# A change to a kernel

A Trainium2 kernel in Tile. Each change is traced through the code before it is run; then its result is given, and at the end why.

## The inputs

From the reference program:

~~~python
D_MODEL = 1024
BATCH = 1
SEQ = 256
DEPTH = 2
GRID_W = 64
CTX_LEN = 256
MLSTM_HEADS = 4
MLSTM_HEAD_DIM = D_MODEL // MLSTM_HEADS
D_MLSTM = MLSTM_HEADS * MLSTM_HEAD_DIM
MLSTM_CHUNK = 64
QK_CONV = 5
N_GATES = 2 * 2 * MLSTM_HEADS
FOURIER_GROUPS = 4
D_FOURIER = D_MODEL
FOURIER_GROUP_DIM = D_FOURIER // FOURIER_GROUPS
D_CONV = D_MODEL
DW_KERNEL = 31
D_FF = 2816
N_BRANCH = 3
D_BRANCH = D_MODEL
ALPHA = (2 * DEPTH) ** 0.25
BETA = (8 * DEPTH) ** -0.25
LN_EPS = 1e-5
IN_SIZES = (D_MLSTM, D_MLSTM, D_MLSTM, N_GATES, D_MLSTM, D_FOURIER, D_CONV, D_CONV, N_BRANCH * D_MODEL)
N_IN = sum(IN_SIZES)
N_QKVG = 3 * D_MLSTM + N_GATES
kernel_name = "hybrid_mlstm_fnet_conformer_prefix_dit"
_drawn_inputs = setup_inputs
def setup_inputs(seed: int = 0) -> dict:
    key = jax.random.key(seed)
    ks = jax.random.split(key, 24)
    nrm = lambda k, s: jax.random.normal(k, s, dtype=jnp.float32)
    i_bias = 0.1 * nrm(ks[10], (DEPTH, 2, 1, MLSTM_HEADS))
    f_bias = jnp.linspace(3.0, 6.0, MLSTM_HEADS, dtype=jnp.float32) + 0.1 * nrm(ks[11], (DEPTH, 2, 1, MLSTM_HEADS))
    return {
        "x": nrm(ks[0], (BATCH, SEQ, D_MODEL)),
        "c": nrm(ks[1], (BATCH, D_MODEL)),
        "ctx": nrm(ks[2], (BATCH, CTX_LEN, D_MODEL)),
        "c_ctx": nrm(ks[3], (D_MODEL,)),
        "w_ada": nrm(ks[4], (DEPTH, D_MODEL, 9 * D_MODEL)) * (0.5 * D_MODEL ** -0.5),
        "b_ada": 0.02 * nrm(ks[5], (DEPTH, 9 * D_MODEL)),
        "ln_g": 1.0 + 0.02 * nrm(ks[6], (DEPTH, 3, D_MODEL)),
        "ln_b": 0.02 * nrm(ks[7], (DEPTH, 3, D_MODEL)),
        "ffn_w1": nrm(ks[8], (DEPTH, 2, D_MODEL, D_FF)) * D_MODEL ** -0.5,
        "ffn_w3": nrm(ks[9], (DEPTH, 2, D_MODEL, D_FF)) * D_MODEL ** -0.5,
        "ffn_w2": nrm(ks[12], (DEPTH, 2, D_FF, D_MODEL)) * (D_FF ** -0.5 * BETA),
        "w_in": nrm(ks[13], (DEPTH, D_MODEL, N_IN)) * D_MODEL ** -0.5,
        "b_gates": jnp.concatenate([i_bias, f_bias], axis=2).reshape(DEPTH, N_GATES),
        "qk_conv_w": nrm(ks[14], (DEPTH, QK_CONV, 2 * D_MLSTM)) * QK_CONV ** -0.5,
        "mh_norm_g": 1.0 + 0.02 * nrm(ks[15], (DEPTH, D_MLSTM)),
        "dw_w": nrm(ks[16], (DEPTH, DW_KERNEL, D_CONV)) * DW_KERNEL ** -0.5,
        "dw_b": 0.02 * nrm(ks[17], (DEPTH, D_CONV)),
        "conv_norm_g": 1.0 + 0.02 * nrm(ks[18], (DEPTH, D_CONV)),
        "conv_norm_b": 0.02 * nrm(ks[19], (DEPTH, D_CONV)),
        "w_branch": nrm(ks[20], (DEPTH, N_BRANCH, D_BRANCH, D_MODEL)) * D_BRANCH ** -0.5,
        "w_out": nrm(ks[21], (DEPTH, D_MODEL, D_MODEL)) * (D_MODEL ** -0.5 * BETA),
    }
def setup_inputs(seed=0):
    import zlib
    import numpy as np
    out = dict(_drawn_inputs(seed))
    spreads = {}
    factors = {'ctx': 2.706,
     'c_ctx': 3.442,
     'b_ada': 5.534,
     'mh_norm_g': 49.999,
     'dw_b': 8.0,
     'conv_norm_g': 38.649,
     'conv_norm_b': 36.773}
    for name, (base, spread) in spreads.items():
        noise = np.random.default_rng([zlib.crc32(name.encode()), seed]).standard_normal(out[name].shape)
        drawn = base * np.exp(spread * noise) if base else spread * noise
        out[name] = jnp.asarray(drawn.astype(out[name].dtype))
    for name, factor in factors.items():
        out[name] = (out[name] * factor).astype(out[name].dtype)
    return out
~~~

## The kernel

This version passes the check below. Parts that the changes do not touch are left out, as marked.

~~~python
import math
from contextlib import ExitStack
import numpy as np
import concourse.bass as bass
from concourse import mybir
F32 = mybir.dt.float32
F32R = mybir.dt.float32r
AF = mybir.ActivationFunctionType
ALU = mybir.AluOpType
PSUM = bass.MemoryType.PSUM
L = 2
P = 128
D = 1024
KT = 8
TX = 256
NH = 4
DH = 256
FF = 2816
FT = 22
GROUPS = [range(0, 6), range(6, 14), range(14, 22)]
QKC = 5
DWC = 31
ALPHA = (2 * L) ** 0.25
EPS = 1e-5
GRID_W = 64
C_ADA = 0
C_LNG = 72
C_LNB = 96
C_QK = 120
C_MH = 200
C_DW = 208
C_DWB = 456
C_CNG = 464
C_CNB = 472
C_BG = 480
NPC = 481
T_Q, T_K, T_O, T_F, T_CV, T_CG, T_MG = 0, 8, 16, 24, 32, 40, 48
NST = 72
XR = slice(0, TX)
CR = slice(TX, 2 * TX)
def hybrid_kernel(tc, x, ctx, pos, cc, wada, pcol, w1, w3, w2a, w2b, wst, wv, wg, wbr, wout, dfc, dft, idn, lnrow, out):
    nc = tc.nc
    es = ExitStack()
    cst = es.enter_context(tc.tile_pool(name="cst", bufs=1))
    wp = es.enter_context(tc.tile_pool(name="wp", bufs=4))
    sp = es.enter_context(tc.tile_pool(name="sp", bufs=1))
    sm = es.enter_context(tc.tile_pool(name="sm", bufs=1))
    mmp = es.enter_context(tc.tile_pool(name="mmp", bufs=4, space=PSUM))
    atp = es.enter_context(tc.tile_pool(name="atp", bufs=4, space=PSUM))
    drp = es.enter_context(tc.tile_pool(name="drp", bufs=1, space=bass.MemoryType.DRAM))
    cnt = [0]
    def nm(s):
        cnt[0] += 1
        return f"{s}_{cnt[0]}"
    def slot(name, w=512, dt=F32):
        return sp.tile([P, 516], dt, tag="S", bufs=NS, name=nm(name))[:, :w]
    def pair(name, T):
        if T <= 256:
            t = slot(name, 512, F32R)
            return t[:, 0:T], t[:, 256:256 + T]
        return slot(name + "H", T, F32R), slot(name + "L", T, F32R)
    def aslot(name, w=512, dt=F32):
        return sp.tile([P, 516], dt, tag="A", bufs=NA, name=nm(name))[:, :w]
    def apair(name, T):
        if T <= 256:
            t = aslot(name, 512, F32R)
            return t[:, 0:T], t[:, 256:256 + T]
        return aslot(name + "H", T, F32R), aslot(name + "L", T, F32R)
    def own(name, bufs, w=512, full=512):
        return sp.tile([P, full], F32, tag=name, bufs=bufs, name=nm(name))[:, :w]
    def small(name, w, bufs=1):
        return sm.tile([P, w], F32, tag=name, bufs=bufs, name=nm(name))
    def bank(pool, name):
        return pool.tile([P, 512], F32, tag="ps", name=nm(name))
    act = nc.scalar.activation
    V = nc.vector
    PE = nc.tensor
    ident = cst.tile([P, P], F32, name="ident")
    nc.sync.dma_start(out=ident, in_=idn)
    sc = cst.tile([P, KT, 32], F32, name="sc")
    cct = cst.tile([P, KT, 2], F32, name="cct")
    nc.sync.dma_start(out=cct, in_=cc)
    pc = cst.tile([P, L, NPC], F32, name="pc")
    pw = aslot("pw", 272).rearrange("p (k c) -> p k c", k=4)
    onem = cst.tile([P, P], F32, name="onem")
    nc.gpsimd.memset(onem, 1.0 / D)
    ones = cst.tile([P, TX], F32, name="ones")
    nc.gpsimd.memset(ones, 1.0)
    mhalf = cst.tile([P, 8], F32, name="mhalf")
# ... lines 90 to 92 left out
    pick = cst.tile([P, 2, 32], F32, name="pick")
    nc.gpsimd.memset(pick, 0.0)
    for s in range(2):
        nc.gpsimd.memset(pick[:, s, s:s + 1], 1.0)
    RT = cst.tile([P, 512], F32, name="RT")
    RM = cst.tile([P, 512], F32, name="RM")
    RMh = cst.tile([P, 512], F32R, name="RMh")
    RMl = cst.tile([P, 512], F32R, name="RMl")
    identr = cst.tile([P, P], F32R, name="identr")
    V.tensor_copy(identr, ident)
    me = cst.tile([P, 2], F32, name="me")
    nc.gpsimd.memset(RT, 0.0)
    nc.gpsimd.memset(RM, 0.0)
    nc.gpsimd.memset(me, 0.0)
    ada = [cst.tile([P, 9, 2, KT], F32, name=f"ada{l}") for l in range(L)]
    mod = [cst.tile([P, 3, 2, 2, KT], F32, name=f"mod{l}") for l in range(L)]
    lng = cst.tile([P, L, 2, 24], F32, name="lng")
    qkw = cst.tile([P, L, 80], F32, name="qkw")
    dww = cst.tile([P, L, 256], F32, name="dww")
    mhg = cst.tile([P, L, KT], F32, name="mhg")
    def col(l, c):
        return pc[:, l, c:c + 1]
    def prep_params():
        for l in range(L):
            V.tensor_scalar(lng[:, l, 0, :], pc[:, l, C_LNG:C_LNG + 24], ALPHA, None, op0=ALU.mult)
            V.tensor_scalar(lng[:, l, 1, :], pc[:, l, C_LNB:C_LNB + 24], ALPHA, None, op0=ALU.mult)
            V.tensor_copy(qkw[:, l, 0:40], pc[:, l, C_QK:C_QK + 40])
            V.tensor_scalar(qkw[:, l, 40:80], pc[:, l, C_QK + 40:C_QK + 80], DH ** -0.5, None, op0=ALU.mult)
            V.tensor_scalar(dww[:, l, 0:248], pc[:, l, C_DW:C_DW + 248], 0.5, None, op0=ALU.mult)
            V.tensor_scalar(mhg[:, l, :], pc[:, l, C_MH:C_MH + 8], 0.5, None, op0=ALU.mult)
    queue = []
    busy = [False]
    def bg(n):
        if busy[0]:
            return
        busy[0] = True
        while n > 0 and queue:
            try:
                next(queue[0])
                n -= 1
            except StopIteration:
                queue.pop(0)
        busy[0] = False
    def flush():
        while queue:
            bg(1)
    rate = [0.0]
    debt = [0.0]
    def tick():
        debt[0] += rate[0]
        n = int(debt[0])
        debt[0] -= n
        bg(n)
    def wchunk(src, w=1024):
        tick()
        with tc.high_priority(offset=PRE):
            raw = wp.tile([P, 1024], F32, tag="raw", bufs=NR, name=nm("raw"))[:, :w]
            nc.sync.dma_start(out=raw, in_=src)
            hi = wp.tile([P, 1024], F32R, tag="hi", bufs=NW, name=nm("whi"))[:, :w]
            lo = wp.tile([P, 1024], F32R, tag="lo", bufs=NW, name=nm("wlo"))[:, :w]
            act(hi, raw, AF.Copy)
            V.tensor_tensor(lo, raw, hi.bitcast(F32), op=ALU.subtract)
        return hi, lo
    def split_into(h, l, src):
        act(h, src, AF.Copy)
        V.tensor_tensor(l, src, h.bitcast(F32), op=ALU.subtract)
    def mm3(ps, W, X, ks, cs, first=True, last=True):
        n = len(ks)
        for i, kt in enumerate(ks):
            wh = W[0][:, i * P:(i + 1) * P]
            wl = W[1][:, i * P:(i + 1) * P]
            xh, xl = X[kt][0][:, cs], X[kt][1][:, cs]
            PE.matmul(ps, wh, xh, start=first and i == 0, stop=False)
            PE.matmul(ps, wh, xl, start=False, stop=False)
            PE.matmul(ps, wl, xh, start=False, stop=last and i == n - 1)
    def proj(tiles, X, nk, T, halves):
        parts = [XR, CR] if halves and T == 512 else [slice(0, T)]
        for r in parts:
            for ps, W, *x_only in tiles:
                if r == XR or not any(x_only):
                    mm3(ps[:, r], W, X, range(nk), r)
    def streams(T):
        return [(0, XR)] if T == TX else [(0, XR), (1, CR)]
    def ada_job(l, v):
        for half in range(2):
            accs = [own("acc", 2) for _ in range(2)]
            for kt in range(0, KT, 2):
                raw = wp.tile([P, 1024], F32, tag="raw", bufs=NR, name=nm("araw"))
                nc.sync.dma_start(out=raw.rearrange("p (k c) -> p k c", k=2),
                                  in_=wada[l, kt * P:(kt + 2) * P, v * D + 512 * half:v * D + 512 * half + 512]
                                  .rearrange("(k p) c -> p k c", k=2))
                for k in range(2):
                    w = raw[:, 512 * k:512 * k + 512]
                    for s in range(2):
                        c = sc[:, kt + k, s:s + 1]
                        if kt + k == 0:
                            V.tensor_scalar(accs[s], w, c, None, op0=ALU.mult)
                        else:
                            V.scalar_tensor_tensor(accs[s], w, c, accs[s], op0=ALU.mult, op1=ALU.add)
                yield
            ps = bank(atp, "adaps")
            for s in range(2):
                for j in range(4):
                    PE.matmul(ps[32 * j:32 * j + 32, 0:P], pick[:, s, :], accs[s][:, j * P:(j + 1) * P],
                              start=s == 0, stop=s == 1)
            rows = own("adar", 1, 256, 256)[:, 0:P]
            act(rows, ps[:, 0:P], AF.Copy)
            pt = bank(atp, "adat")
            PE.transpose(pt[:, 0:P], rows, ident)
            view = pt[:, 0:P].rearrange("p (j q) -> p j q", j=4)
            c = C_ADA + 8 * v + 4 * half
            for s in range(2):
                V.tensor_tensor(ada[l][:, v, s, 4 * half:4 * half + 4], view[:, :, s], pc[:, l, c:c + 4], op=ALU.add)
            yield
        sub, kind = divmod(v, 3)
        if kind == 2 and sub != 1:
            V.tensor_scalar(ada[l][:, v, :, :], ada[l][:, v, :, :], 0.5, None, op0=ALU.mult)
        if kind == 1:
            for s in range(2):
                sh, scl = ada[l][:, v - 1, s, :], ada[l][:, v, s, :]
                A, B = mod[l][:, sub, 0, s, :], mod[l][:, sub, 1, s, :]
                pl, ps_ = (l, sub - 1) if sub else (l - 1, 2)
                g = pc[:, pl, C_LNG + 8 * ps_:C_LNG + 8 * ps_ + 8]
                b = pc[:, pl, C_LNB + 8 * ps_:C_LNB + 8 * ps_ + 8]
                V.scalar_tensor_tensor(A, scl, 1.0, g, op0=ALU.add, op1=ALU.mult)
                V.scalar_tensor_tensor(B, scl, 1.0, b, op0=ALU.add, op1=ALU.mult)
                V.tensor_tensor(B, B, sh, op=ALU.add)
    def modcol(l, sub, which, s, dt):
        return mod[l][:, sub, which, s, dt:dt + 1]
    def gatecol(l, sub, s, dt):
        return ada[l][:, 3 * sub + 2, s, dt:dt + 1]
    class Norm:
        def __init__(self):
            self.acc = {}
            self.rest = {0: [], 1: []}
        def add(self, s, y, late=False):
            if late:
                q = own("sq", 2, 256, 256)
                act(q, y, AF.Square)
                self.rest[s].append((y[:, 0:P], y[:, P:2 * P], q[:, 0:P], q[:, P:2 * P]))
                return
            if s not in self.acc:
                a = self.acc[s] = own("acc", 2)
                act(a[:, 256:512], y, AF.Square)
                V.tensor_copy(a[:, 0:256], y)
                return
            a = self.acc[s]
            q = own("sq", 2, 256, 256)
            act(q, y, AF.Square)
            V.tensor_tensor(a[:, 0:256], a[:, 0:256], y, op=ALU.add)
            V.tensor_tensor(a[:, 256:512], a[:, 256:512], q, op=ALU.add)
        def token_stats(self, s, pool=atp, center=None):
            ps = bank(pool, "lnps")
            for j in range(4):
                parts = [self.acc[s][:, j * P:(j + 1) * P]] + [t[j] for t in self.rest[s]]
                for n, a in enumerate(parts):
                    PE.matmul(ps[:, j:j + 1], a, onem[:, 0:1], start=n == 0, stop=n == len(parts) - 1)
            st = small("lnst", 4, 2)
            V.tensor_copy(st, ps[:, 0:4])
            red = small("lnred", 2, 2)
            V.scalar_tensor_tensor(red, st[:, 0:2], -1.0, st[:, 0:2], op0=ALU.mult, op1=ALU.mult)
            V.scalar_tensor_tensor(red, st[:, 2:4], EPS, red, op0=ALU.add, op1=ALU.add)
            rr = small("lnrr", 4, 2)
            nc.gpsimd.tensor_tensor(rr[:, 0:2], red, mhalf[:, 0:2], op=ALU.pow)
            if center:
                center(st)
            else:
                V.scalar_tensor_tensor(rr[:, 2:4], st[:, 0:2], -1.0, rr[:, 0:2], op0=ALU.mult, op1=ALU.mult)
            return rr
        def stats(self, s):
            rr = self.token_stats(s)
            pb = bank(atp, "lnb")
            for j in range(4):
                PE.matmul(pb[:, j * P:(j + 1) * P], rr[:, j:j + 1].to_broadcast([P, P]), ident, start=True, stop=True)
            bc = own("lnbc", 2)
            act(bc, pb, AF.Copy)
            return bc
    def norm_tile(bc, y):
        V.tensor_tensor(y, y, bc[:, 0:256], op=ALU.mult)
        V.tensor_tensor(y, y, bc[:, 256:512], op=ALU.add)
    def new_operand(T):
        return [pair("op", T) for _ in range(KT)]
    def modulate(src, U, dt, l, sub, s, r):
        u = own("u", 3, 256, 256)
        act(u, src, AF.Identity, scale=modcol(l, sub, 0, s, dt), bias=modcol(l, sub, 1, s, dt))
        split_into(U[dt][0][:, r], U[dt][1][:, r], u)
    def ln_close(bc, s, r, ys, nxt, U):
        for dt in range(KT):
            y = ys[dt][:, r]
            norm_tile(bc, y)
            modulate(y, U, dt, nxt[0], nxt[1], s, r)
    later = []
    def rescale(ys, l, j):
        for dt in range(KT):
            y = ys[dt]
            act(y, y, AF.Identity, scale=lng[:, l, 0, 8 * j + dt:8 * j + dt + 1],
                bias=lng[:, l, 1, 8 * j + dt:8 * j + dt + 1])
    def run_later():
        while later:
            later.pop(0)()
    class Output:
        def __init__(self):
            self.rows = []
            for n in range(4):
                t = aslot("lnrow")
                nc.sync.dma_start(out=t, in_=lnrow[:, n, :])
                self.rows.append(t)
            self.ps = [[bank(atp, "outps") for _ in range(2)] for _ in range(2)]
        def add(self, dt, y, g):
            c = dt % 4 * P
            yg = own("u", 3, 256, 256)
            act(yg, y, AF.Copy, scale=g)
            for tt in range(2):
                PE.transpose(self.ps[dt // 4][tt][:, c:c + P], yg[:, tt * P:(tt + 1) * P], ident)
        def finish(self, N):
            cent = {}
            def center(st):
                nm_ = small("nmean", 2)
                V.tensor_scalar(nm_, st[:, 0:2], -1.0, None, op0=ALU.mult)
                for hf in range(2):
                    for tt in range(2):
                        cent[hf, tt] = o = aslot("outs")
                        V.scalar_tensor_tensor(o, self.rows[hf], nm_[:, tt:tt + 1], self.ps[hf][tt],
                                               op0=ALU.mult, op1=ALU.add)
            rr = N.token_stats(0, mmp, center)
            for hf in range(2):
                for tt in range(2):
                    o = cent[hf, tt]
                    V.scalar_tensor_tensor(o, o, rr[:, tt:tt + 1], self.rows[2 + hf], op0=ALU.mult, op1=ALU.add)
                    nc.sync.dma_start(out=out[tt * P:(tt + 1) * P, hf * 512:hf * 512 + 512], in_=o)
    def residual(ps, ys, dt, l, sub, s, r, psr):
        V.scalar_tensor_tensor(ys[dt][:, r], ps[:, psr], gatecol(l, sub, s, dt), ys[dt][:, r],
                               op0=ALU.mult, op1=ALU.add)
    def closing(srcs, ys, l, sub, T, get_chunk, X, ks, nxt, post):
        N = Norm()
        O = Output() if nxt is None else None
        tail = TAIL if T == 512 else 0
        U = None
        for dt in range(KT - tail):
            ps = bank(mmp, "clo")
            mm3(ps[:, 0:T], get_chunk(dt), X, ks, slice(0, T))
            for s, r in streams(T):
                residual(ps, ys, dt, l, sub, s, r, r)
                N.add(s, ys[dt][:, r], T == TX and dt >= KT - LATE2)
            if O and dt:
                O.add(dt - 1, ys[dt - 1], col(l, C_LNG + 8 * sub + dt - 1))
        bcs = {}
        if tail:
            W = {dt: get_chunk(dt) for dt in range(KT - tail, KT)}
            for s, r in streams(T):
                for dt in range(KT - tail, KT):
                    ps = bank(mmp, "clo")
                    mm3(ps[:, 0:256], W[dt], X, ks, r)
                    residual(ps, ys, dt, l, sub, s, r, slice(0, 256))
                    N.add(s, ys[dt][:, r], dt >= KT - (LATE1 if s else LATE0))
                bcs[s] = N.stats(s)
        if O:
            O.add(KT - 1, ys[KT - 1], col(l, C_LNG + 8 * sub + KT - 1))
            O.finish(N)
            return None
        U = new_operand(T)
        for s, r in streams(T):
            ln_close(bcs[s] if s in bcs else N.stats(s), s, r, ys, nxt, U)
        later.append(lambda y=ys: rescale(y, l, sub))
        return U
    def ffn(l, i, X, ys, T, nxt):
        sub = 2 * i
        G = {}
        def gated(fts, halves=False):
            tiles = []
            for ft in fts:
                for n, w in enumerate((w1, w3)):
                    W = ready[ft][n] if ft in ready else wchunk(w[l, i, ft])
                    tiles.append((bank(mmp, "ffps"), W))
                ready.pop(ft, None)
            proj(tiles, X, KT, T, halves)
            for n, ft in enumerate(fts):
                p1, p3 = tiles[2 * n][0], tiles[2 * n + 1][0]
                sg = aslot("sg", T)
                act(sg, p1[:, 0:T], AF.Silu)
                V.tensor_tensor(sg, p3[:, 0:T], sg, op=ALU.mult)
                G[ft] = pair("g", T) if T == TX else (aslot("gh", T, F32R), slot("gl", T, F32R))
                split_into(G[ft][0], G[ft][1], sg)
        gated([0, 1], not ready)
        run_later()
        for ft in range(2, 7):
            gated([ft])
        for gi, grp in enumerate(GROUPS):
            def chunk(dt):
                if gi == 0:
                    return wchunk(w2a[l, i, dt], 768)
                return wchunk(w2b[l, i, gi - 1, dt])
            if gi == 2:
                flush()
                U = closing(None, ys, l, sub, T, chunk, G, list(grp), nxt, None)
                break
            for dt in range(KT):
                ps = bank(mmp, "w2ps")
                mm3(ps[:, 0:T], chunk(dt), G, list(grp), slice(0, T))
                for s, r in streams(T):
                    residual(ps, ys, dt, l, sub, s, r, r)
            for ft in grp:
                del G[ft]
            for ft in range(grp[-1] + 2, min(grp[-1] + 10, FT)):
                gated([ft])
        return U
    def conv_taps(dst, src, wcols, n, T):
        dv = dst.rearrange("p (s t) -> p s t", t=TX)
        sv = src.rearrange("p (s t) -> p s t", t=TX)
        for j in range(n):
            o = j - n // 2
            if o == 0:
                continue
            a, b = max(0, -o), TX - max(0, o)
            V.scalar_tensor_tensor(dv[:, :, a:b], sv[:, :, a + o:b + o], wcols[:, j:j + 1], dv[:, :, a:b],
                                   op0=ALU.mult, op1=ALU.add)
            yield
    def mixer(l, X, ys, nxt):
        TQ = 512 if l == 0 else TX
        last = l == L - 1
        hs = drp.tile([KT, P, TQ], F32, name=f"hs{l}")
        cs = drp.tile([KT, P, TQ], F32, name=f"cs{l}")
# ... lines 415 to 417 left out
        for t in (T_K, T_K + 1, T_Q):
            early[t] = bank(atp, "qk")
            first.append((early[t], wchunk(wst[l, t]), t == T_Q and last))
        proj(first, X, KT, 512, True)
        (restore,) = later
        del later[:]
        for dt in range(KT):
            nc.sync.dma_start(out=hs[dt], in_=ys[dt][:, 0:TQ])
# ... lines 426 to 431 left out
        act(lf, lf, AF.Ln, bias=ones[:, 0:1])
        V.tensor_scalar(mn, gs, 0.0, None, op0=ALU.min)
        V.tensor_tensor(lf, mn, lf, op=ALU.subtract)
        RF = aslot("RF")
        for s, r in ((1, CR), (0, XR)):
            for d in range(2):
                q = 64 * d
                def rev(ap):
                    return ap[:, ::-1] if d else ap
                V.tensor_tensor_scan(rev(RF[q:q + 4, r]), ones[q + 32:q + 36, :], rev(lf[q + 32:q + 36, r]), 0.0,
                                     op0=ALU.mult, op1=ALU.add)
                V.tensor_tensor(RT[q:q + 4, r], gs[q:q + 4, r], RF[q:q + 4, r], op=ALU.subtract)
                V.tensor_tensor_scan(rev(RM[q:q + 4, r]), rev(RT[q:q + 4, r]), rev(RT[q:q + 4, r]),
                                     0.0 if s else me[q:q + 4, 0:1], op0=ALU.max, op1=ALU.max)
                V.tensor_tensor(RT[q + 32:q + 36, r], RF[q:q + 4, r], RM[q:q + 4, r], op=ALU.add)
                if s:
                    e = r.start if d else r.stop - 1
                    V.tensor_tensor(me[q:q + 4, 0:1], RF[q:q + 4, e:e + 1], RM[q:q + 4, e:e + 1], op=ALU.add)
                    V.tensor_copy(me[q:q + 4, 1:2], RF[q:q + 4, e:e + 1])
        pt = bank(atp, "gt")
        for tt in range(4):
            PE.transpose(pt[:, tt * P:(tt + 1) * P], RT[:, tt * P:(tt + 1) * P], ident)
        pv = pt.rearrange("p (t d q) -> p t d q", t=4, d=2)
        acol = small("acol", 32).rearrange("p (t d h) -> p t d h", t=4, d=2)
        enm = small("enm", 32).rearrange("p (t d h) -> p t d h", t=4, d=2)
        V.tensor_copy(acol, pv[:, :, :, 0:4])
        act(enm, pv[:, :, :, 32:36], AF.Exp, scale=-1.0)
        split_into(RMh, RMl, RM)
        E = small("E", 8)
        idv = ident.rearrange("p (d q) -> p d q", d=2)[:, :, 0:4]
        V.tensor_scalar(E.rearrange("p (d h) -> p d h", d=2), idv, me[:, 1:2], None, op0=ALU.mult)
        pe = bank(atp, "pe")
        PE.matmul(pe[:, 0:8], ones[:, 0:P], E, start=True, stop=True)
        fend = small("fend", 8)
        V.tensor_copy(fend, pe[:, 0:8])
# ... lines 467 to 469 left out
        NC = Norm()
        def conv_job(dt):
            pcv = bank(mmp, "cv")
            proj([(pcv, wchunk(wst[l, T_CV + dt]))], X, KT, TQ, False)
            yield
            pcg = bank(mmp, "cg")
            proj([(pcg, wchunk(wst[l, T_CG + dt]))], X, KT, TQ, False)
            yield
            z = own("cz", 1, TQ)
            act(z, pcg[:, 0:TQ], AF.Tanh, scale=0.5)
            V.scalar_tensor_tensor(z, z, 1.0, pcv[:, 0:TQ], op0=ALU.add, op1=ALU.mult)
            y = own("cy", 1, TQ)
            wc = dww[:, l, 31 * dt:31 * dt + 31]
            act(y, z, AF.Identity, scale=wc[:, 15:16], bias=col(l, C_DWB + dt))
            for n, _ in enumerate(conv_taps(y, z, wc, DWC, TQ)):
                if n % 2:
                    yield
            for s, r in streams(TQ):
                NC.add(s, y[:, r])
            nc.sync.dma_start(out=cs[dt], in_=y)
            yield
        for dt in range(KT):
            queue.append(conv_job(dt))
        rate[0] = (RC1 if last else RC0) / 100
        Ha = [slot("ha", TQ) for _ in range(KT)]
        Vt = {}
        def qk_tile(t, tile, T):
            if t + tile in early:
                ps = early.pop(t + tile)
            else:
                ps = bank(mmp, "qk")
                proj([(ps, wchunk(wst[l, t + tile]))], X, KT, T, False)
            o = slot("qk", T)
            w = qkw[:, l, 5 * (t + tile):5 * (t + tile) + 5]
            act(o, ps[:, 0:T], AF.Identity, scale=w[:, 2:3])
            for _ in conv_taps(o, ps[:, 0:T], w, QKC, T):
                pass
            return o
        def v_pair(hp):
            Ws = [wchunk(wv[l, hp, c]) for c in range(4)]
            for t0 in (0, 2):
                pss = [bank(mmp, "v") for _ in range(2)]
                for kt in range(KT):
                    wh, wl = (w[:, (kt % 2) * 512:(kt % 2) * 512 + 512] for w in Ws[kt // 2])
                    for ps, tt in zip(pss, (t0, t0 + 1)):
                        xh, xl = (a[:, tt * P:(tt + 1) * P] for a in X[kt])
                        PE.matmul(ps, xh, wh, start=kt == 0, stop=False)
                        PE.matmul(ps, xh, wl, start=False, stop=False)
                        PE.matmul(ps, xl, wh, start=False, stop=kt == KT - 1)
                for ps, tt in zip(pss, (t0, t0 + 1)):
                    v = slot("v", 516)
                    vv = v.rearrange("p (h e) -> p h e", h=2)
                    act(vv[:, :, 0:256], ps.rearrange("p (h e) -> p h e", h=2), AF.Copy)
                    V.tensor_scalar(vv[:, :, 256:258], vv[:, :, 0:2], 1.0, 1.0, op0=ALU.min, op1=ALU.max)
                    Vt[2 * hp, tt] = v[:, 0:257]
                    Vt[2 * hp + 1, tt] = v[:, 258:515]
        lay = [[(0, 0, 256), (256, 128, 128)], [(0, 0, 128), (128, 0, 256)]]
        def weigh(h, s, qT, kT):
            c0 = TX * s
            def scores(k0):
                ps = bank(atp, "pS")
                for st in range(2):
                    for kt in range(2):
                        PE.matmul(ps[:, st * 256:(st + 1) * 256], kT[kt][:, k0 + st * P:k0 + (st + 1) * P],
                                  qT[kt][:, c0:c0 + 256], start=kt == 0, stop=kt == 1)
                return ps
            pS = scores(c0)
            pC = scores(TX) if s == 0 else None
            Pm, Pc = [], []
            for d in range(2):
                pb = bank(atp, "pb")
                pick = identr[:, 64 * d + h:64 * d + h + 1].to_broadcast([P, P])
                PE.matmul(pb[:, 0:256], pick, RMh[:, c0:c0 + 256], start=True, stop=False)
                PE.matmul(pb[:, 0:256], pick, RMl[:, c0:c0 + 256], start=False, stop=True)
                if s == 0:
                    w = aslot("pc")
                    for st in range(2):
                        act(w[:, st * 256:(st + 1) * 256], pb[:, 0:256], AF.Exp, scale=-1.0,
                            bias=actx[:, st, d, h:h + 1])
                    V.tensor_tensor(w, pC, w, op=ALU.mult)
                    Pc.append(w)
                pm = aslot("pm", 384)
                for st, (c, t, n) in enumerate(lay[d]):
                    act(pm[:, c:c + n], pb[:, t:t + n], AF.Exp, scale=-1.0, bias=acol[:, 2 * s + st, d, h:h + 1])
                    dc = c + (st * P - t)
                    sgn = -1 if d else 1
                    nc.gpsimd.affine_select(pm[:, dc:dc + P], pm[:, dc:dc + P], pattern=[[sgn, P]],
                                            compare_op=ALU.is_ge, fill=0.0, base=0, channel_multiplier=-sgn)
                    V.tensor_tensor(pm[:, c:c + n], pS[:, st * 256 + t:st * 256 + t + n], pm[:, c:c + n], op=ALU.mult)
                Pm.append(pm)
            return Pm, Pc
        def values(h, s, Pm, Pc):
            hh = aslot("hh")
            for tt in range(2):
                ho = hh[:, tt * 256:(tt + 1) * 256]
                rc = small("rc", 2, 4)
                for d in range(2):
                    pn = bank(atp, "pn")
                    terms = []
                    for st, (c, t, n) in enumerate(lay[d]):
                        if t <= tt * P < t + n:
                            cc_ = c + tt * P - t
                            terms.append((Pm[d][:, cc_:cc_ + P], Vt[h, 2 * s + st]))
                    if s == 0:
                        for st in range(2):
                            terms.append((Pc[d][:, st * 256 + tt * P:st * 256 + (tt + 1) * P], Vt[h, 2 + st]))
                    for n, (a, b) in enumerate(terms):
                        PE.matmul(pn[:, 0:257], a, b, start=n == 0, stop=n == len(terms) - 1)
                    act(rc[:, d:d + 1], pn[:, 256:257], AF.Abs)
                    V.tensor_scalar(rc[:, d:d + 1], rc[:, d:d + 1], enm[:, 2 * s + tt, d, h:h + 1], None, op0=ALU.max)
                    V.reciprocal(rc[:, d:d + 1], rc[:, d:d + 1])
                    if d == 0:
                        act(ho, pn[:, 0:256], AF.Copy, scale=rc[:, 0:1])
                    else:
                        V.scalar_tensor_tensor(ho, pn[:, 0:256], rc[:, 1:2], ho, op0=ALU.mult, op1=ALU.add)
                st6 = small("st6", 6, 4)
# ... lines 586 to 588 left out
                rs = small("rs", 2, 4)
                V.tensor_scalar(rs[:, 0:1], mv[:, 1:2], EPS, None, op0=ALU.add)
                nc.gpsimd.tensor_tensor(rs[:, 1:2], rs[:, 0:1], mhalf[:, 0:1], op=ALU.pow)
                V.tensor_scalar(ho, ho, mv[:, 0:1], rs[:, 1:2], op0=ALU.subtract, op1=ALU.mult)
            return hh
        def gated_heads(h, s, hh, so):
            c0 = TX * s
            pT = bank(atp, "pT")
            for vt in range(2):
                for tt in range(2):
                    PE.transpose(pT[:, vt * 256 + tt * P:vt * 256 + tt * P + P],
                                 hh[:, tt * 256 + vt * P:tt * 256 + vt * P + P], ident)
            for vt in range(2):
                V.tensor_tensor(Ha[2 * h + vt][:, c0:c0 + 256], pT[:, vt * 256:(vt + 1) * 256],
                                so[vt][:, c0:c0 + 256], op=ALU.mult)
        gates = {}
        def gate_ahead(b, dt):
            pm_ = bank(mmp, "mg")
            proj([(pm_, wchunk(wst[l, T_MG + 8 * b + dt]))], X, KT, TQ, False)
            gates[b, dt] = th = aslot("th", TQ)
            act(th, pm_[:, 0:TQ], AF.Tanh, scale=0.5)
        done = []
        kTs = {}
        def keys(h):
            if h < NH and h not in kTs:
                kTs[h] = [qk_tile(T_K, 2 * h + i, 512) for i in range(2)]
        for h in range(NH):
# ... lines 616 to 619 left out
            qT = [qk_tile(T_Q, 2 * h + i, TQ) for i in range(2)]
            while done:
                gated_heads(*done.pop(0))
            if KA >> l & 1:
# ... lines 624 to 627 left out
            for i in range(2):
                dt = 2 * h + i
                ps = bank(mmp, "o")
                proj([(ps, wchunk(wst[l, T_O + dt]))], X, KT, TQ, False)
                o = slot("so", TQ)
                act(o, ps[:, 0:TQ], AF.Tanh, scale=0.5)
# ... lines 634 to 637 left out
        for dt in range(LA0):
            gate_ahead(0, dt)
        while done:
            gated_heads(*done.pop(0))
        merged = [None] * KT
        def branch(b, H, at=None, do=None):
            for dt in range(KT):
                if dt == at:
                    do()
                if (b, dt) not in gates:
                    gate_ahead(b, dt)
                th = gates.pop((b, dt))
                pb_ = bank(mmp, "br")
                proj([(pb_, wchunk(wbr[l, b, dt]))], H, KT, TQ, False)
                if b == 0:
                    merged[dt] = slot("mrg", TQ)
                    V.scalar_tensor_tensor(merged[dt], th, 1.0, pb_[:, 0:TQ], op0=ALU.add, op1=ALU.mult)
                else:
                    V.scalar_tensor_tensor(th, th, 1.0, pb_[:, 0:TQ], op0=ALU.add, op1=ALU.mult)
                    V.tensor_tensor(merged[dt], merged[dt], th, op=ALU.add)
        def operand_of(src):
            U = []
            for dt in range(KT):
                U.append(pair("op", TQ))
                split_into(U[dt][0], U[dt][1], src[dt])
            return U
        def table(src, w):
            raw = aslot("tabr", w)
            nc.sync.dma_start(out=raw, in_=src)
            t = (aslot("tabh", w, F32R), aslot("tabl", w, F32R))
            split_into(t[0], t[1], raw)
            return t
        chan = table(dfc, 512)
        time = [table(dft[:, k, :], 516) for k in range(2)]
        branch(0, operand_of(Ha))
        del Ha
        mid = small("mid", 16)
        midr = [sm.tile([P, 16], F32R, tag=t, bufs=1, name=nm(t)) for t in ("midh", "midl")]
        Hb = [None] * KT
        def groups(g):
            fT = []
            for i in range(2):
                ps = bank(mmp, "f")
                proj([(ps, wchunk(wst[l, T_F + 2 * g + i]))], X, KT, TQ, False)
                f = apair("f", TQ)
                split_into(f[0], f[1], ps[:, 0:TQ])
                fT.append(f)
            return fT
# ... lines 686 to 710 left out
        def over_time(g, s, r, pq):
            ps = bank(atp, "hb")[:, 0:TX + 2]
            n = 0
            for tt in range(2):
                for part in range(2):
                    ph, pl = (a[:, part * P:(part + 1) * P] for a in pq[tt])
                    ch, cl = (a[:, part * 258:(part + 1) * 258] for a in time[tt])
                    PE.matmul(ps, ph, ch, start=n == 0, stop=False)
                    PE.matmul(ps, ph, cl, start=False, stop=False)
                    PE.matmul(ps, pl, ch, start=False, stop=n == 3)
                    n += 1
            fwd, bwd = ps[:, 0:TX], ps[:, 1:TX + 1][:, ::-1]
            split_into(Hb[g][0][:, r], Hb[g][1][:, r], fwd)
            split_into(Hb[4 + g][0][:, r], Hb[4 + g][1][:, r], bwd)
        ahead = FG1 if TQ == TX else FG0
        fT = [groups(g) for g in range(ahead)]
        for g in range(4):
# ... lines 728 to 733 left out
            if ahead == 0:
                for s, r in streams(TQ):
                    over_time(g, s, r, over_channels(g, s, fT[g]))
            else:
                pqs = [over_channels(g, s, fT[g]) for s, r in streams(TQ)]
                if g + ahead < 4:
                    fT.append(groups(g + ahead))
                for s, r in streams(TQ):
                    over_time(g, s, r, pqs[s])
        n = 8 * len(streams(TQ))
        split_into(midr[0][:, 0:n], midr[1][:, 0:n], mid[:, 0:n])
        ps = bank(atp, "mid")[0:4]
        for s, r in streams(TQ):
            for tt in range(2):
                mh, ml = (m[:, (2 * s + tt) * 4:(2 * s + tt) * 4 + 4] for m in midr)
                ch, cl = (a[:, 0:TX] for a in time[tt])
                PE.matmul(ps[:, r], mh, ch, start=tt == 0, stop=False)
                PE.matmul(ps[:, r], mh, cl, start=False, stop=False)
                PE.matmul(ps[:, r], ml, ch, start=False, stop=tt == 1)
        rows = [a[0:4] for a in apair("mid", TQ)]
        split_into(rows[0], rows[1], ps[:, 0:TQ])
# ... lines 755 to 759 left out
        def conv_norm():
            flush()
            rate[0] = 0.0
            bcs = [NC.stats(s) for s, r in streams(TQ)]
            for dt in range(KT):
# ... lines 765 to 772 left out
        branch(1, Hb, CNAT, conv_norm)
        del Hb
        for dt in range(LA2):
            gate_ahead(2, dt)
        branch(2, Hc)
        del Hc
        M = []
        ys = []
        for dt in range(KT):
# ... lines 782 to 784 left out
            M.append(m)
            merged[dt] = None
            y = slot("y", TQ)
            nc.sync.dma_start(out=y, in_=hs[dt])
            ys.append(y)
        restore(ys)
        U = closing(None, ys, l, 1, TQ, lambda dt: wchunk(wout[l, dt]), M, range(KT), nxt, None)
        return U, ys
    U = new_operand(512)
    ys = [slot("y") for _ in range(KT)]
    ready = {}
    for part in range(4):
# ... lines 797 to 799 left out
        for kt in range(0, KT, 2):
            raw = wp.tile([P, 1024], F32, tag="raw", bufs=NR, name=nm("araw"))
# ... lines 802 to 805 left out
            for k in range(2):
                for j in range(4):
                    PE.matmul(ps[32 * j:32 * j + 32, 0:P], sc[:, kt + k, :],
                              raw[:, 512 * k + P * j:512 * k + P * j + P],
                              start=kt + k == 0, stop=kt + k == KT - 1)
            if part == 0 and kt == 0:
                nc.sync.dma_start(out=pw, in_=pos)
                nc.sync.dma_start(out=pc, in_=pcol)
            if kt % 4 == 2:
                dt = 2 * part + kt // 4
                nc.sync.dma_start(out=ys[dt][:, XR], in_=x[:, dt, :])
                nc.sync.dma_start(out=ys[dt][:, CR], in_=ctx[:, dt, :])
                yv = ys[dt][:, XR].rearrange("p (r c) -> p r c", c=GRID_W)
                pv = pw[:, dt, 0:4].unsqueeze(2) if dt < 4 else pw[:, dt - 4, 4:4 + GRID_W].unsqueeze(1)
                V.tensor_tensor(yv, yv, pv.to_broadcast([P, 4, GRID_W]), op=ALU.add)
        rows = own("adar", 1, 256, 256)[:, 0:P]
        act(rows, ps[:, 0:P], AF.Copy)
        pt = bank(atp, "adat")
        PE.transpose(pt[:, 0:P], rows, ident)
        view = pt[:, 0:P].rearrange("p (v hf q) -> p v hf q", v=2, hf=2)
        for v in range(2):
            bias = pc[:, 0, C_ADA + 8 * v + 2 * part:C_ADA + 8 * v + 2 * part + 2]
            for s in range(2):
                V.tensor_tensor(ada[0][:, v, s, k2], view[:, v, :, s], bias, op=ALU.add)
        for s in range(2):
            V.tensor_scalar(mod[0][:, 0, 0, s, k2], ada[0][:, 1, s, k2], 1.0, None, op0=ALU.add)
            V.tensor_copy(mod[0][:, 0, 1, s, k2], ada[0][:, 0, s, k2])
        for dt in dts:
            for s, r in streams(512):
                modulate(ys[dt][:, r], U, dt, 0, 0, s, r)
        ready.setdefault(part // 2, []).append(wchunk((w1, w3)[part % 2][0, 0, part // 2]))
    for dt in range(KT):
        act(ys[dt], ys[dt], AF.Copy, scale=ALPHA)
    prep_params()
    queue.extend(ada_job(0, v) for v in range(2, 9))
    rate[0] = RA0 / 100
    U = ffn(0, 0, U, ys, 512, (0, 1))
    flush()
    rate[0] = 0.0
    U, ys = mixer(0, U, ys, (0, 2))
    queue.extend(ada_job(1, v) for v in range(9))
    rate[0] = RA1 / 100
    U = ffn(0, 1, U, ys, 512, (1, 0))
    flush()
    U = ffn(1, 0, U, ys, 512, (1, 1))
    U, ys = mixer(1, U, ys, (1, 2))
    ffn(1, 1, U, ys, TX, None)
    es.close()
NS = 40
NA = 14
NR = 4
NW = 5
PRE = 120
HP = 300
TAIL = 4
LATE0 = 1
LATE1 = 0
LATE2 = 1
FG0 = 1
FG1 = 1
KA = 3
RA0 = 125
RA1 = 160
RC0 = 240
RC1 = 255
LA0 = 3
LA1 = 0
LA2 = 2
CNAT = 6
def _tiles(w, cols):
    *lead, K, M = w.shape
    n = len(lead)
    a = w.reshape(*lead, K // P, P, M // cols, cols)
    a = a.transpose(*range(n), n + 2, n + 1, n, n + 3)
    return np.ascontiguousarray(a).reshape(*lead, M // cols, P, K // P * cols)
def _cols(a):
    *lead, K = a.shape
    a = a.reshape(*lead, K // P, P)
    return np.moveaxis(a, -1, 0)
def _sincos(rows, cols, d):
    quarter = d // 4
    f = np.float32
    omega = f(1.0) / (f(10000.0) ** (np.arange(quarter, dtype=f) / f(quarter)))
    r = np.arange(rows, dtype=f)[:, None] * omega
    c = np.arange(cols, dtype=f)[:, None] * omega
    re = np.concatenate([np.sin(r), np.cos(r)], axis=-1)
    ce = np.concatenate([np.sin(c), np.cos(c)], axis=-1)
    return np.concatenate([re.T.reshape(4, P, rows), ce.T.reshape(4, P, cols)], axis=2).transpose(1, 0, 2).astype(f)
def _feature_major(a):
    return np.ascontiguousarray(a.T.reshape(KT, P, -1).transpose(1, 0, 2))
def layout(i):
    i = {k: np.asarray(v) for k, v in i.items()}
    a = {}
    a["x"] = _feature_major(i["x"][0])
    a["ctx"] = _feature_major(i["ctx"][0])
    a["pos"] = _sincos(TX // GRID_W, GRID_W, D)
# ... lines 902 to 930 left out
    k = np.arange(P)
    own = np.concatenate([256 * q + k for q in range(4)] + [256 * q + np.where(k, 256 - k, P) for q in range(4)])
    wb = np.array(i["w_branch"])
    wb[:, 1] = wb[:, 1, own]
    a["wbr"] = _tiles(wb, P)
    a["wout"] = _tiles(i["w_out"], P)
    n = np.arange(TX)
    ang = 2 * math.pi * ((n[:, None] * n[None, :]) % TX) / TX
    cos, sin = (f(ang).astype(np.float32) / np.float32(16) for f in (np.cos, np.sin))
    a["dfc"] = np.concatenate([cos[:, 0:P + 1], sin[:, 1:P]], axis=1).reshape(2, P, 256).transpose(1, 0, 2).reshape(P, 512)
# ... lines 941 to 946 left out
NAMES = ["x", "ctx", "pos", "cc", "wada", "pcol", "w1", "w3", "w2a", "w2b", "wst", "wv", "wg", "wbr", "wout", "dfc",
         "dft", "idn", "lnrow"]
def kernel(**inputs):
# ... lines 950 to 952 left out
    arrays = {f"in_{k}_dram": v for k, v in layout(inputs).items()}
    nc = bacc.Bacc("TRN2", target_bir_lowering=False, num_devices=1)
    aps = []
    for k in NAMES:
        v = arrays[f"in_{k}_dram"]
        aps.append(nc.dram_tensor(f"in_{k}_dram", v.shape, mybir.dt.from_np(v.dtype), kind="ExternalInput").ap())
    o = nc.dram_tensor("out_0_dram", (TX, D), F32, kind="ExternalOutput").ap()
# ... lines 960 to 964 left out
~~~

## The check

Each version is built for the chip and then run in the instruction-level simulator with its race detector on. The run must end, and the outputs must be finite and agree with the reference within bounds. A version can fail by a data race, a semaphore race, a deadlock, NaN or inf, wrong values, a read of memory that it has not written, or a refusal by the build. The simulator fills memory that was never written with NaN and refuses most reads of bytes that still belong to an earlier tile. Tile gives a tile its slot at its first write; tiles of one tag take their slots in the order in which the code first writes them, while other ready work may be reordered; a deadlock over slots is found when the kernel is built.

## Change 1, to the kernel above

~~~diff
--- before.py
+++ after.py
@@ -174,8 +174,9 @@
     def streams(T):
         return [(0, XR)] if T == TX else [(0, XR), (1, CR)]
     def ada_job(l, v):
+        ss = range(1 if l == L - 1 and v > 4 else 2)
         for half in range(2):
-            accs = [own("acc", 2) for _ in range(2)]
+            accs = [own("acc", 2) for _ in ss]
             for kt in range(0, KT, 2):
                 raw = wp.tile([P, 1024], F32, tag="raw", bufs=NR, name=nm("araw"))
                 nc.sync.dma_start(out=raw.rearrange("p (k c) -> p k c", k=2),
@@ -183,7 +184,7 @@
                                   .rearrange("(k p) c -> p k c", k=2))
                 for k in range(2):
                     w = raw[:, 512 * k:512 * k + 512]
-                    for s in range(2):
+                    for s in ss:
                         c = sc[:, kt + k, s:s + 1]
                         if kt + k == 0:
                             V.tensor_scalar(accs[s], w, c, None, op0=ALU.mult)
@@ -191,24 +192,24 @@
                             V.scalar_tensor_tensor(accs[s], w, c, accs[s], op0=ALU.mult, op1=ALU.add)
                 yield
             ps = bank(atp, "adaps")
-            for s in range(2):
+            for s in ss:
                 for j in range(4):
                     PE.matmul(ps[32 * j:32 * j + 32, 0:P], pick[:, s, :], accs[s][:, j * P:(j + 1) * P],
-                              start=s == 0, stop=s == 1)
+                              start=s == 0, stop=s == ss[-1])
             rows = own("adar", 1, 256, 256)[:, 0:P]
             act(rows, ps[:, 0:P], AF.Copy)
             pt = bank(atp, "adat")
             PE.transpose(pt[:, 0:P], rows, ident)
             view = pt[:, 0:P].rearrange("p (j q) -> p j q", j=4)
             c = C_ADA + 8 * v + 4 * half
-            for s in range(2):
+            for s in ss:
                 V.tensor_tensor(ada[l][:, v, s, 4 * half:4 * half + 4], view[:, :, s], pc[:, l, c:c + 4], op=ALU.add)
             yield
         sub, kind = divmod(v, 3)
         if kind == 2 and sub != 1:
             V.tensor_scalar(ada[l][:, v, :, :], ada[l][:, v, :, :], 0.5, None, op0=ALU.mult)
         if kind == 1:
-            for s in range(2):
+            for s in ss:
                 sh, scl = ada[l][:, v - 1, s, :], ada[l][:, v, s, :]
                 A, B = mod[l][:, sub, 0, s, :], mod[l][:, sub, 1, s, :]
                 pl, ps_ = (l, sub - 1) if sub else (l - 1, 2)
@@ -538,9 +539,9 @@
             Pm, Pc = [], []
             for d in range(2):
                 pb = bank(atp, "pb")
-                pick = identr[:, 64 * d + h:64 * d + h + 1].to_broadcast([P, P])
-                PE.matmul(pb[:, 0:256], pick, RMh[:, c0:c0 + 256], start=True, stop=False)
-                PE.matmul(pb[:, 0:256], pick, RMl[:, c0:c0 + 256], start=False, stop=True)
+                one = identr[:, 64 * d + h:64 * d + h + 1].to_broadcast([P, P])
+                PE.matmul(pb[:, 0:256], one, RMh[:, c0:c0 + 256], start=True, stop=False)
+                PE.matmul(pb[:, 0:256], one, RMl[:, c0:c0 + 256], start=False, stop=True)
                 if s == 0:
                     w = aslot("pc")
                     for st in range(2):
@@ -837,17 +838,20 @@
     for dt in range(KT):
         act(ys[dt], ys[dt], AF.Copy, scale=ALPHA)
     prep_params()
-    queue.extend(ada_job(0, v) for v in range(2, 9))
-    rate[0] = RA0 / 100
+    jobs = [(0, v) for v in range(2, 9)] + [(1, v) for v in range(9)]
+    def background(n, r):
+        queue.extend(ada_job(*j) for j in jobs[:n])
+        del jobs[:n]
+        rate[0] = r / 100
+    background(J0, RA0)
     U = ffn(0, 0, U, ys, 512, (0, 1))
-    flush()
     rate[0] = 0.0
     U, ys = mixer(0, U, ys, (0, 2))
-    queue.extend(ada_job(1, v) for v in range(9))
-    rate[0] = RA1 / 100
+    background(J1, RA1)
     U = ffn(0, 1, U, ys, 512, (1, 0))
-    flush()
+    background(len(jobs), RA2)
     U = ffn(1, 0, U, ys, 512, (1, 1))
+    rate[0] = 0.0
     U, ys = mixer(1, U, ys, (1, 2))
     ffn(1, 1, U, ys, TX, None)
     es.close()
@@ -864,8 +868,11 @@
 FG0 = 1
 FG1 = 1
 KA = 3
-RA0 = 125
-RA1 = 160
+J0 = 6
+J1 = 5
+RA0 = 110
+RA1 = 90
+RA2 = 90
 RC0 = 240
 RC1 = 255
 LA0 = 3
~~~

### Trace

1. The hunks, in order.
   - `ada_job` gains `ss = range(1 if l == L - 1 and v > 4 else 2)`. Tag "acc" (bufs 2) takes one tile instead of two for those jobs.
   - The accumulation loop over raw weights runs over `ss`.
   - The pick matmuls into the "adaps" bank (tag "ps" of atp) run over `ss`, with `stop=s == ss[-1]`; the writes to `ada[l][:, v, s, ...]` run over `ss`.
   - The `kind == 1` loop that writes `mod` runs over `ss`. The `kind == 2` line stands between these edits, unaltered.
   - In `weigh`, the local `pick` is renamed `one`.
   - The sixteen jobs go into `jobs`, split 6 / 5 / 5 by `background`. Two outer `flush()` calls after ffn go, and `rate[0] = 0.0` is added before mixer(1).
   - Constants: J0=6, J1=5, RA0=110, RA1=90, RA2=90.

2. `ss` by value. L = 2, so for l=0 it is `range(2)` for every v. For l=1 and v=0..4 it is `range(2)`, and for v=5,6,7,8 it is `range(1)`, whose last element is 0. Both `accs[s]` and `ss[-1]` are valid for either range.

3. PSUM for a one-stream job. For s=0 and j=0..3, `PE.matmul(ps[32 * j:32 * j + 32, 0:P], pick[:, s, :], ...)` runs with start true and stop true. The four outputs cover partitions 0-31, 32-63, 64-95 and 96-127, one quadrant each. The Trainium skill's PSUM page says that a starting matmul clears bits per bank and written quadrant, so the groups do not disturb one another. `act(rows, ps[:, 0:P], ...)` reads 128 partitions x 128 columns, all written: `pick[:, 0, :]` is 1 in column 0 and 0 elsewhere, giving the sum in row 32j and zeros in the rest. The transpose and `view[:, :, 0]` then read written data. For two streams the matmuls are as before.

4. Are the "acc" slots in trouble with a single tile per half? Two slots rotate, and each accumulator's last reader is its pick matmul. The Norm users of "acc" start in `closing`, after `if gi == 2: flush()`. A single tile needs fewer slots, and it is released after its four matmuls. This cannot form a cycle.

5. Who reads ada[1] for v > 4, s=1? Mixer(1) has `TQ = TX`, so `streams(T)` gives only s=0, and its closing uses `gatecol(1, 1, 0, dt)` and `modcol(1, 2, ., 0, dt)`. ffn(1,1) runs with T=TX and reads `gatecol(1, 2, 0, dt)`. No consumer among these takes s=1.

6. The job itself has a reader, however. At its end: `if kind == 2 and sub != 1: V.tensor_scalar(ada[l][:, v, :, :], ada[l][:, v, :, :], 0.5, ...)`.
   - v=2: sub 0, kind 2; both streams were written.
   - v=5: sub 1, so the line is skipped.
   - v=8: divmod(8, 3) = (2, 2), so the line runs. For l=0 both streams were written. For l=1, `ss = range(1)` and only `ada[1][:, 8, 0, 0:8]` was written, by the two halves. The operand `ada[1][:, 8, :, :]` is 2 x 8 columns on 128 partitions, and its second eight columns are read.

7. Could another line have written `ada[1][:, 8, 1, :]`? `ada = [cst.tile([P, 9, 2, KT], F32, ...)]` has no memset after it in the printed code. The left-out lines 90 to 92 stand before that allocation and cannot name `ada`. The prologue writes `ada[0][:, v, s, k2]` for v=0,1 only. The remaining writer is `ada_job(1, 8)`, whose write loop stops at s=0. The left-out pieces of the prologue concern layer 0's first two vectors, as the printed lines around them show. `cst` has bufs=1 with its own name per tile, so the bytes have no earlier owner; they are plainly unwritten and hold the fill of NaN. The tensor_scalar reads 8 columns x 128 partitions of never-written memory.

8. Is job (1,8) certain to run? The list has 7 + 9 = 16 jobs. J0 takes (0,2)..(0,7), J1 takes (0,8),(1,0)..(1,3), and `len(jobs)` = 5 takes (1,4)..(1,8). In ffn(1,0), `flush()` at gi == 2 drains the queue to StopIteration, so the tail after the last yield runs. No schedule avoids it.

9. Gate timing of (0,2) in ffn(0,0). `ready` holds ft 0 and 1, so `gated([0, 1])` makes no tick. ft 2..6 makes 10 ticks, and `chunk(0)` the 11th, before `residual`. At 1.10 that totals 12 yields. Job 2 has 2 x 5 = 10 yields, and the 11th `next` that counts belongs to job 3, after job 2's tail. The gate is written and halved in time, even with float rounding on the tenth tick.

10. Gate timing of (0,8) in ffn(0,1). Ticks: 4 + 10 + 1 = 15, times 0.90 = 13.5, at least 13 yields, above 11. The gate is written before its first read.

11. Modulation timing. Closing of ffn(0,0) wants mod[0] sub 1 (v 3,4); mixer(0) wants gate v=5 and mod sub 2 (v 6,7). All are in the first six and flushed. Closing of ffn(0,1) wants (1,0),(1,1), in the second group. ffn(1,0) wants gate (1,2), also there; its closing wants (1,3),(1,4), both flushed, and v=4 still serves both streams for T=512.

12. Do the removed outer flushes leave work? Each ffn flushes before `closing`, and nothing is enqueued in between, so the removed calls met an empty queue. `queue.extend(...)` consumes `jobs[:n]` before `del jobs[:n]`. Rates left nonzero only tick an empty queue.

13. The rename in `weigh`: `one` is used by both matmuls in the next lines, and the outer `pick` of `ada_job` is a different scope, so nothing changes. The `kind == 1` loop for v=7 writes and reads s=0 only, which is consistent.

14. Weighing: the schedule, slots and PSUM groups hold. One fault is certain on every schedule: the halving of `ada[1][:, 8, :, :]` takes in the stream-1 half that no instruction writes. The NaN would stay in columns that nobody consumes, so final values would not reveal it; the read itself is what should stop the run. The forecast is a refused read of never-written memory, with NaN on the way as the second label for the same event.

Verdict before the run: it reads memory that it has not written, or goes out of bounds (chance of passing: 7 in 100).

### Result

The version read memory that it had not written, or went out of bounds.

~~~text
RuntimeError: Attempt to read data for sbuf tensor ada1_105 (id: 22) accessed memory that's partially uninitialized
~~~

## Trying a fix

Steps 6 and 7 found this fault: the refused tensor `ada1_105` is `ada[1]`, partially uninitialized because job (1, 8) halves both streams after writing stream 0 alone. A repair should confine the halving to the streams in `ss`; a memset would only fill columns that nothing consumes.

~~~diff
--- before.py
+++ after.py
@@ -208,5 +208,5 @@
         sub, kind = divmod(v, 3)
         if kind == 2 and sub != 1:
-            V.tensor_scalar(ada[l][:, v, :, :], ada[l][:, v, :, :], 0.5, None, op0=ALU.mult)
+            V.tensor_scalar(ada[l][:, v, 0:len(ss), :], ada[l][:, v, 0:len(ss), :], 0.5, None, op0=ALU.mult)
         if kind == 1:
             for s in ss:
~~~

For job (1, 8) `len(ss)` is 1, so the halving reads and writes only the eight columns that its two halves wrote; for jobs (0, 2), (0, 8) and (1, 2) it is 2 and the operand is unchanged. The `mod` loop already runs over `ss`. The remaining risk is a second fault that the refused read hid, such as a gate read before its job under the new rates, or a slot cycle; the trace's counts speak against both. Chance of passing: 90 in 100.

The patched version passed the check.

The run confirms that with the `0:len(ss)` slice no unwritten bytes are read and the outputs agree, in this build; it was not run on a chip. The patch cures the fault: job (1, 8) halves only the columns that it wrote. It adds no order and gives up no overlap or part of the change, and the printed code shows no other place to mend. The 6 / 5 / 5 split and the rates passed together with it and were not tested alone.

## Why change 1 failed

The rule comes from the stated check: a read of never-written bytes such as this `tensor_scalar`'s is refused, whether or not its result is used. Before the change the `for s in range(2)` writes of `ada_job` filled both streams, so the whole-slice halving was covered.

On a chip (not run), stale bytes would be halved in place. Layer 1 uses gate 8 only in the last ffn with T = `TX`, where `streams` yields s = 0, so only the checker objects.

The trace in hindsight. The forecast was right, by the true cause; step 6 decided it, with 7 and 8 closing other writers and schedules. Step 4 is false in one place: "The Norm users of "acc" start in `closing`". `conv_job` also calls `NC.add`, which takes `own("acc", 2)` inside the mixer; the ada queue is already drained there, so its conclusion stands. Recounted and sound: 16 jobs split 6 / 5 / 5, 11 ticks at 1.10 giving 12 yields, 15 ticks giving 13.5. Step 7 leaned on left-out prologue lines, and the message settles that some bytes of `ada[1]` had no writer. The failing run left the timing in steps 9 to 11 open; the patched version, with the same split and rates, passed, which bears it out for this build.

To carry over. When a change narrows the writes of a buffer to fewer streams, check every read of that buffer, in whatever function it stands, against what is still written; whole-slice reads such as in-place scalings between the edited loops are easily missed.
